# A change to a kernel

A Trainium2 kernel in Tile. Each change is traced through the code before it is run; then its result is given, and at the end why.

## The inputs

From the reference program:

~~~python
D_MODEL = 1024
BATCH = 1
SEQ = 256
DEPTH = 2
MLSTM_HEADS = 4
MLSTM_HEAD_DIM = D_MODEL // MLSTM_HEADS
MLSTM_WIDTH = MLSTM_HEADS * MLSTM_HEAD_DIM
MLSTM_CHUNK = 64
QK_CONV_WIDTH = 4
CONV_WIDTH = D_MODEL
SHORT_CONV_K = 3
D_FF = 3584
N_EXPERTS = 8
TOP_K = 2
N_DENSE = (DEPTH + 1) // 2
N_MOE = DEPTH // 2
ALPHA = (2 * DEPTH) ** 0.25
BETA = (8 * DEPTH) ** -0.25
LN_EPS = 1e-5
SPLIT_SIZES = (2 * MLSTM_WIDTH, MLSTM_WIDTH, MLSTM_WIDTH, MLSTM_HEADS, MLSTM_HEADS,
               CONV_WIDTH, CONV_WIDTH, CONV_WIDTH, D_MODEL, D_MODEL)
PROJ_WIDTH = sum(SPLIT_SIZES)
kernel_name = 'hybrid_mlstm_shortconv_moe_deepnorm'
_drawn_inputs = setup_inputs
def setup_inputs(seed: int = 0) -> dict:
    key = jax.random.key(seed)
    ks = jax.random.split(key, 20)
    f32 = jnp.float32
    nrm = lambda k, shape, scale: jax.random.normal(k, shape, f32) * scale
    D, H, W, Wc = D_MODEL, MLSTM_HEADS, MLSTM_WIDTH, CONV_WIDTH
    b_gates = jnp.concatenate(
        [nrm(ks[5], (DEPTH, H), 0.1),
         jnp.linspace(3.0, 6.0, H, dtype=f32)[None, :] + nrm(ks[6], (DEPTH, H), 0.1)], axis=-1)
    return {
        'x': nrm(ks[0], (BATCH, SEQ, D), 1.0),
        'c': nrm(ks[1], (BATCH, D), 1.0),
        'w_ada': nrm(ks[2], (DEPTH, D, 6 * D), 0.5 * D ** -0.5),
        'b_ada': nrm(ks[3], (DEPTH, 6 * D), 0.02),
        'w_in': nrm(ks[4], (DEPTH, D, PROJ_WIDTH), D ** -0.5),
        'b_gates': b_gates,
        'conv_qk': nrm(ks[7], (DEPTH, QK_CONV_WIDTH, 2 * W), QK_CONV_WIDTH ** -0.5),
        'hn_gain': 1.0 + nrm(ks[8], (DEPTH, W), 0.05),
        'conv_short': nrm(ks[9], (DEPTH, SHORT_CONV_K, Wc), SHORT_CONV_K ** -0.5),
        'w_out': nrm(ks[10], (DEPTH, D, D), BETA * D ** -0.5),
        'ln_g': 1.0 + nrm(ks[11], (DEPTH, 2, D), 0.05),
        'ln_b': nrm(ks[12], (DEPTH, 2, D), 0.02),
        'dense_w13': nrm(ks[13], (N_DENSE, D, 2 * D_FF), D ** -0.5),
        'dense_w2': nrm(ks[14], (N_DENSE, D_FF, D), BETA * D_FF ** -0.5),
        'w_router': nrm(ks[15], (N_MOE, D, N_EXPERTS), D ** -0.5),
        'moe_w13': nrm(ks[16], (N_MOE, N_EXPERTS, D, 2 * D_FF), D ** -0.5),
        'moe_w2': nrm(ks[17], (N_MOE, N_EXPERTS, D_FF, D), BETA * D_FF ** -0.5),
    }
def setup_inputs(seed=0):
    import zlib
    import numpy as np
    out = dict(_drawn_inputs(seed))
    spreads = {}
    factors = {'hn_gain': 3.098}
    for name, (base, spread) in spreads.items():
        noise = np.random.default_rng([zlib.crc32(name.encode()), seed]).standard_normal(out[name].shape)
        drawn = base * np.exp(spread * noise) if base else spread * noise
        out[name] = __import__('jax').numpy.asarray(drawn.astype(out[name].dtype))
    for name, factor in factors.items():
        out[name] = (out[name] * factor).astype(out[name].dtype)
    return out
~~~

## The kernel

This version passes the check below. Parts that the changes do not touch are left out, as marked.

~~~python
from collections import deque
from contextlib import ExitStack
import concourse.bass as bass
import concourse.tile as tile
from concourse import mybir
from concourse._compat import with_exitstack
from concourse.masks import make_identity
F32 = mybir.dt.float32
F32R = mybir.dt.float32r
BF = mybir.dt.bfloat16
I32 = mybir.dt.int32
AF = mybir.ActivationFunctionType
OP = mybir.AluOpType
AX = mybir.AxisListType
IN_ORDER = {mybir.EngineType.DVE, mybir.EngineType.Activation}
D = 1024
S = 256
H = 4
DH = 256
FF = 3584
NE = 8
KC = D // 128
STEPS = FF // 512
ALPHA = 4.0 ** 0.25
EPS = 1e-5
OFF = 1000.0
NRAW = 4
NRAW_MOE = 7
# ... lines 29 to 34 stand in the diff
SH_A, SC_A, G_A, SH_F, SC_F, G_F = range(6)
IN_GROUPS = [C_V, C_V + 512] + [C_QK + g * 512 for g in range(4)] + [
    c0 + h2 * 512 for h2 in range(2) for c0 in (C_CC, C_CX, C_CB, C_GB, C_O, C_GA)]
@with_exitstack
def trunk(ctx: ExitStack, tc: tile.TileContext, x, c, w_ada, b_ada, w_in, w_gates, b_gates, conv_qk,
          hn_gain, conv_short, w_out, ln_g, ln_b, dense_w13, dense_w2, w_router, moe_w13,
          moe_w2, out):
    nc = tc.nc
    V, A, T, G = nc.vector, nc.scalar, nc.tensor, nc.gpsimd
    const = ctx.enter_context(tc.tile_pool(name="const", bufs=1))
    wts = ctx.enter_context(tc.tile_pool(name="wts", bufs=1))
    big = ctx.enter_context(tc.tile_pool(name="big", bufs=6))
    half = ctx.enter_context(tc.tile_pool(name="half", bufs=5))
    rows = ctx.enter_context(tc.tile_pool(name="rows", bufs=1))
    small = ctx.enter_context(tc.tile_pool(name="small", bufs=2))
    before_moe = ctx.enter_context(ExitStack())
    dense = before_moe.enter_context(tc.tile_pool(name="dense", bufs=1))
    psum = ctx.enter_context(tc.tile_pool(name="psum", bufs=8, space=bass.MemoryType.PSUM))
    def bank(shape=(128, 512), name="bank"):
        return psum.tile(list(shape), F32, tag="bank", name=name)
# ... lines 55 to 58 left out
    def h4(name, dt=F32, shape=(128, 4, S)):
        return half.tile(list(shape), dt, tag="h4", name=name)
# ... lines 61 to 64 left out
        V.tensor_tensor(lo, src, hi.bitcast(F32), op=OP.subtract)
# ... lines 66 to 72 left out
    ring("raw", [wts.tile([128, 2048], F32, name=f"raw{i}") for i in range(NRAW)])
    for n in ("hi", "lo"):
        ring(n, [(wts if i < NHI_MOE else dense).tile([128, 1024], F32R, name=f"{n}{i}") for i in range(NHI)])
    def reorder(name, tiles):
# ... lines 77 to 80 left out
        t[1] = [x for x in tiles if x not in old] + [x for x in old if x in tiles]
    loads = [0]
    def load(unit_):
        src, a = unit_[0:2]
        raw = turn("raw")
        loads[0] += 1
        nc.sync.dma_start(raw, src)
        return raw.rearrange("p (a b) -> p a b", a=a)
    def convert(raw, later=False):
        a = raw.shape[1]
        hi = turn("hi").rearrange("p (a b) -> p a b", a=a)
        lo = turn("lo").rearrange("p (a b) -> p a b", a=a)
        A.copy(hi, raw)
        if not later:
            V.tensor_tensor(lo, raw, hi.bitcast(F32), op=OP.subtract)
        return (hi, lo, raw) if later else (hi, lo)
    def halves(raw):
# ... lines 98 to 106 stand in the diff
        loaded.extend((h, unit_[2], loads[0]) for h in halves(load(unit_)))
    def load_ahead(n):
        while len(loaded) < n and fits():
            load_one()
    def next_half():
        load_ahead(1)
        return convert(loaded.popleft()[0], True)
    def low(hi, lo, raw):
        V.tensor_tensor(lo, raw, hi.bitcast(F32), op=OP.subtract)
        return hi, lo, None, None
    def convert_ahead(n, least=0):
        while sum(x[0] is not None for x in made) < n or len(made) < least:
            load_ahead(1)
            if not loaded:
                break
            raw, kind, i = loaded.popleft()
            hl = (None, None) if kind == "plain" else convert(raw)
            made.append((*hl, None, None) if kind == "split" else (*hl, raw, i))
    def state():
        return [list(q) for q in (plan, loaded, made)], {k: t[0] for k, t in turns.items()}, loads[0]
    def restore(st):
        for q, old in zip((plan, loaded, made), st[0]):
            q.clear()
            q.extend(old)
        for k, n in st[1].items():
# ... lines 132 to 144 stand in the diff
    def cols(w, group, kind="split"):
        return [(w[:, group * 2 + kh, :], 4, kind) for kh in range(2)]
    def rows_of(w, u0, n=2, kind="split"):
        return [(w[:, u0 + u, :], 2, kind) for u in range(n)]
    def units_of(w):
        return w.rearrange("u p n -> p u n")
    def kview(w):
        return w.rearrange("(c p) n -> p c n", p=128)
    ident = const.tile([128, 128], F32, name="ident")
    make_identity(nc, ident)
    both = const.tile([128, 64], F32, name="both")
    V.tensor_tensor(both, ident[:, 0:64], ident[:, 64:128], op=OP.add)
    ones = const.tile([128, 128], F32, name="ones")
    V.memset(ones, 1.0)
    neghalf = const.tile([128, 1], F32, name="neghalf")
    V.memset(neghalf, -0.5)
    cT = const.tile([128, 8], F32, name="cT")
    nc.scalar.dma_start(cT, c[0].rearrange("(p j) -> p j", j=8))
    cond = const.tile([128, 8], F32, name="cond")
    A.activation(cond, cT, AF.Silu)
# ... lines 165 to 168 left out
        for d, src in srcs:
# ... lines 170 to 198 left out
    def ada_acc(l, s, hf, accs=None):
        c0 = s * D + hf * 512
        acc = accs or [dense.tile([128, 512], F32, tag=f"acc{i}", bufs=2 - i, name=f"acc{i}") for i in range(2)]
        for jh in range(2):
            raw = load((wada[l][:, (s * 2 + hf) * 2 + jh, :], 4))
# ... lines 204 to 213 left out
    def ada_col(l, s, dst, plus, hf, accs=None):
# ... lines 215 to 243 left out
    def col_tasks(l, s, plus):
        dst = small.tile([128, 8], F32, tag="adac", bufs=4, name="adac")
        tasks.extend([lambda hf=hf: ada_col(l, s, dst, plus, hf) for hf in range(2)])
        return dst
    def row_tasks(l, s):
        dst = (rows if s == G_F else dense).tile([128, D], F32, tag="g1", name="g1")
        tasks.extend([lambda hf=hf: ada_row(l, s, dst, hf) for hf in range(2)])
# ... lines 251 to 253 left out
        V.tensor_scalar(t, var, EPS, None, op0=OP.add)
        G.tensor_tensor(dst, t, neghalf, op=OP.pow)
# ... lines 256 to 290 left out
        for tb in range(2):
# ... lines 292 to 298 left out
        V.tensor_tensor(Gc, g, sc1, op=OP.mult)
        V.tensor_tensor(Bc, b, sc1, op=OP.mult)
        V.tensor_tensor(Bc, Bc, sh, op=OP.add)
        return Gc, Bc
    def affine_tile(n, m):
        return small.tile([128, 512], F32, tag="hf", bufs=2, name="hf").rearrange("p (a b) -> p a b", a=n)[:, :, 0:m]
# ... lines 305 to 311 left out
        for cc in range(4):
# ... lines 313 to 315 left out
    def h_parts(tb, q, pt, Gc, Bc, hi, lo, on_act):
        t = affine_tile(4, 128)
        for cc in range(4):
            ch = q * 4 + cc
            affine(t[:, cc], pt[:, cc], Gc[:, ch:ch + 1], Bc[:, ch:ch + 1], on_act)
        cs, s = slice(q * 4, q * 4 + 4), slice(tb * 128, tb * 128 + 128)
# ... lines 322 to 326 left out
    def tokens_first(norms, z, Gc, Bc, hi, lo, product):
        parts = list(unit())
# ... lines 329 to 354 left out
    def group_half(out_, hi, lo, kh):
        for k2, (whi, wlo) in enumerate(unit()):
            for f in range(4):
                o = out_[f // 2][:, f % 2, :]
                fs = slice(f * 128, f * 128 + 128)
                for kk in range(2):
                    k = kh * 4 + k2 * 2 + kk
                    first = k == 0 and f % 2 == 0
# ... lines 363 to 365 left out
    def group(hi, lo):
        out_ = group_banks()
# ... lines 368 to 370 left out
    def passes(o, ahi, alo, whi, wlo, start, stop):
        T.matmul(o, ahi, whi, start=start, stop=False)
        T.matmul(o, alo, whi, start=False, stop=False)
        T.matmul(o, ahi, wlo, start=False, stop=stop)
    def proj_units(y, parts, k0, ahi, alo, start, stop):
        for tb in range(2):
            ts = slice(tb * 128, tb * 128 + 128)
            for hf in range(2):
                hs = slice(hf * 512, hf * 512 + 512)
# ... lines 380 to 392 left out
        for src, dst in ((slice(4, 8), slice(0, 4)), (slice(0, 4), slice(32, 36))):
# ... lines 394 to 406 left out
        A.activation(e, e, AF.Ln, bias=1.0)
        V.scalar_tensor_tensor(f, f, 0.0, e, op0=OP.min, op1=OP.subtract)
        V.tensor_tensor_scan(bb, ones[0:4, 0:1].to_broadcast([4, S]), f, 0.0, op0=OP.mult, op1=OP.add)
        V.tensor_tensor(r, r, bb, op=OP.subtract)
        V.tensor_tensor_scan(M, r, r, 0.0, op0=OP.max, op1=OP.max)
        V.tensor_tensor(e, bb, M, op=OP.add)
# ... lines 413 to 433 left out
    def head_scores(mix, h, q, k, M, gcol):
# ... lines 435 to 439 left out
        A.activation(W, W, AF.Exp, scale=-1.0)
# ... lines 441 to 443 left out
        ps = bank()
# ... lines 445 to 453 left out
        for tb in range(2):
# ... lines 455 to 479 left out
        for tb in range(2):
# ... lines 481 to 484 left out
    def mixer(ctx, l, z, norms, Gc, Bc, xA, g1):
# ... lines 486 to 494 left out
        hi, lo = t8("h_hi", F32R), t8("h_lo", F32R)
# ... lines 496 to 521 left out
        else:
# ... lines 523 to 530 left out
            parts = tokens_first(norms, z, Gc, Bc, hi, lo, lambda tb, kh, parts: v_half(0, tb, kh, parts))
# ... lines 532 to 539 left out
        lead[0] = AHEAD
# ... lines 541 to 558 left out
        for h2 in range(2):
            i0 = 6 * h2
            b = group(hi, lo)
            cc = h4("cc")
# ... lines 563 to 567 left out
            for i in range(2):
                up = upads[0]
# ... lines 570 to 597 left out
            for i in range(2):
# ... lines 599 to 604 left out
                cs = slice(h2 * 4 + i * 2, h2 * 4 + i * 2 + 2)
# ... lines 606 to 611 left out
        lead[0] = 0
# ... lines 613 to 616 left out
        parts = two_units()
# ... lines 618 to 624 left out
    def ffn(norms, gb, Gc, Bc, l, g1):
        z = tok8("z")
        hi, lo = t8("h_hi", F32R), t8("h_lo", F32R)
        y = []
        def down(j, ghi, glo):
# ... lines 630 to 635 left out
            else:
                parts = two_units()
                convert_ahead(2)
                proj_units(y, parts, 0, ghi, glo, False, True)
        def up_tokens():
            s = h4("s", F32, (128, 2, 512))
            pas = {}
            def s_half(c0, tb, kh, parts):
# ... lines 644 to 646 left out
                for k in range(kh * 4, kh * 4 + 4):
                    whi, wlo = parts[k // 2]
# ... lines 649 to 653 left out
            parts = tokens_first(norms, z, Gc, Bc, hi, lo, lambda tb, kh, parts: s_half(0, tb, kh, parts))
# ... lines 655 to 657 left out
            ghi, glo = h4("g_hi", F32R), h4("g_lo", F32R)
# ... lines 659 to 670 left out
        for j in range(1, STEPS):
# ... lines 672 to 677 left out
            ghi, glo = h4("g_hi", F32R), h4("g_lo", F32R)
# ... lines 679 to 690 left out
    def moe(ctx, norms, gb, Gc, Bc, l, g1):
# ... lines 692 to 694 left out
        def h_out(tb, q, pt, on_act):
            for cc in range(4):
                ch = q * 4 + cc
                affine(hf[:, ch, tb * 128:tb * 128 + 128], pt[:, cc], Gc[:, ch:ch + 1], Bc[:, ch:ch + 1], on_act)
# ... lines 699 to 705 left out
        n1.rstd()
        pts = [z_turned(0, z, q) for q in range(2)]
        for q in range(2):
            h_out(0, q, pts[q], True)
        ws = [next_half() for _ in range(2)]
        n1.out(z)
        before_moe.close()
        const = ctx.enter_context(tc.tile_pool(name="mconst", bufs=1))
        small = ctx.enter_context(tc.tile_pool(name="msmall", bufs=2))
        xgs = ctx.enter_context(tc.tile_pool(name="xgs", bufs=1))
        reorder("raw", [xgs.tile([128, 2048], F32, name=f"raw_moe{i}") for i in range(NRAW_MOE - NRAW - 1)]
# ... lines 717 to 728 stand in the diff
                        channel_multiplier=-1)
        ones_b = const.tile([128, 128], BF, name="ones_b")
        V.memset(ones_b, 1.0)
        lgT = small.tile([128, S], F32, tag="ss", bufs=4, name="lgT")[0:NE]
        def logits(tb):
            pl, ts = bank(), slice(tb * 128, tb * 128 + 128)
            for k in range(KC):
                T.matmul(pl[0:NE, 0:128], wr[:, k], hf[:, k, ts], start=k == 0, stop=k == KC - 1)
            return pl
        pls = [logits(0)]
        pts = [z_turned(1, z, q) for q in range(2)]
        made.append(low(*ws[0]))
        for q in range(2):
            h_out(1, q, pts[q], q == 0)
        A.copy(lgT[:, 0:128], pls[0][0:NE, 0:128])
        pls.append(logits(1))
        made.append(low(*ws[1]))
        A.copy(lgT[:, 128:S], pls[1][0:NE, 0:128])
        pt = bank((128, 2, NE))
        for tb in range(2):
            T.transpose(pt[:, tb], lgT[:, tb * 128:tb * 128 + 128], ident[0:NE, 0:NE])
        def r8(name, n=NE, dt=F32):
            return const.tile([128, 2, n], dt, name=name)
# ... lines 752 to 763 left out
        V.tensor_tensor(mask, oh[0], oh[1], op=OP.add)
        pp = bank((128, 3, NE))
        for o, parts in ((2, ((ones_b, 0), (ones_b, 1))), (0, ((before, 0),)), (1, ((ones_b, 0), (before, 1)))):
# ... lines 767 to 778 left out
        def order():
            key = const.tile([128, NR], F32, name="key")
            V.scalar_tensor_tensor(key, cnt[:, 0:NR], float(NE), iota8[:, 0, 0:NR], op0=OP.mult, op1=OP.subtract)
            above = const.tile([128, NR, NR], F32, name="above")
# ... lines 783 to 789 left out
            def ranked(src, dst):
                t = small.tile([128, NR, NR], F32, tag="rk", bufs=1, name="rk")
                V.tensor_tensor(t, sel_r, src[:, None, 0:NR].to_broadcast([128, NR, NR]), op=OP.mult)
                V.tensor_reduce(dst, t, axis=AX.X, op=OP.add)
            eid = const.tile([128, NR], F32, name="eid")
            ranked(iota8[:, 0], eid)
            V.tensor_copy(ints[:, 0:NR], eid)
            cs = const.tile([128, NR], F32, name="cs")
            ranked(cnt, cs)
            over = const.tile([128, 3], F32, name="over")
            V.tensor_scalar(over[:, 0:1], cnt[:, NR:NE], 128.0, None, op0=OP.is_gt)
            V.tensor_scalar(over[:, 1:2], cs[:, 0:1], 192.0, None, op0=OP.is_gt)
            V.tensor_scalar(over[:, 2:3], cs[:, 1:2], 128.0, None, op0=OP.is_gt)
            most = const.tile([128, 1], F32, name="most")
            V.tensor_reduce(most, over, axis=AX.X, op=OP.max)
            heavy = const.tile([128, 1], F32, name="heavy")
            V.tensor_scalar(heavy, cs[:, 0:1], 128.0, None, op0=OP.is_gt)
            light = const.tile([128, 1], F32, name="light")
            V.tensor_scalar(light, heavy, -1.0, 1.0, op0=OP.mult, op1=OP.add)
            few = const.tile([128, 2], F32, name="few")
            for i, n in enumerate((5, 3)):
# ... lines 811 to 817 stand in the diff
                ranked(gate[:, tb], gate_r[:, tb])
            for dst, src, o0, o6 in ((pos_x, pos_r, -128.0, -64.0), (gate_x, gate_r, 0.0, 0.0)):
                V.tensor_scalar(dst, col(src, 0), o0, heavy, op0=OP.add, op1=OP.mult)
                t = small.tile([128, 2, 1], F32, tag="px", name="px")
                V.tensor_scalar(t, col(src, NR - 1), o6, light, op0=OP.add, op1=OP.mult)
                V.tensor_tensor(dst, dst, t, op=OP.add)
        bits, sets = deque(), {}
        def xset(odd):
            odd %= 2
            if odd not in sets:
                t = (big.tile([128, 2, KC, 128], F32R, tag="t8", name="x_parts1") if odd else
                     xgs.tile([128, 2, KC, 128], F32R, name="x_parts0"))
                sets[odd] = t[:, 0], t[:, 1]
# ... lines 831 to 837 stand in the diff
            Dm = small.tile([128, 2, len(blocks), 128], dt, tag="Dm", bufs=1, name="Dm")
            for tb in range(2):
                for i, pieces in enumerate(blocks):
                    w = 64 if narrow(pieces) else 128
                    for c, (pc, gc, slot) in enumerate(pieces):
                        V.tensor_scalar(Dm[:, tb, i, c * w:c * w + w], slot[:, 0:w], pc[:, tb], None, op0=OP.is_equal)
            return [Dm[:, tb].rearrange("p n s -> p (n s)") for tb in range(2)]
        def gather_z(block, odd):
            Dm, (hi, lo) = places([[block]], F32), xset(odd)
            for c2 in range(KC // 2):
                t = affine_tile(2, 128)
                cs = slice(2 * c2, 2 * c2 + 2)
                for i2 in range(2):
                    ch = 2 * c2 + i2
                    pt = bank((128, 128))
                    for tb in range(2):
                        T.matmul(pt, z[:, tb, ch * 128:ch * 128 + 128], Dm[tb], start=tb == 0, stop=tb == 1)
                    affine(t[:, i2], pt, Gc[:, ch:ch + 1], Bc[:, ch:ch + 1], i2 == 0)
                split(hi[:, cs], lo[:, cs], t)
            return Block(hi, lo, block)
        def gather(blocks, dsts, spread=True):
# ... lines 859 to 861 left out
            runs = [slice(0, n)] if len(set(pair)) == 1 else [slice(i, i + 1) for i in range(n)]
            def channel(ch):
                left[0] -= 1
                pt = bank((128, 2, n, 128))
                copy = A.copy if ch % 2 == 0 else V.tensor_copy
                for r in runs:
                    together = pair[r.start]
                    for o, h in enumerate((hhi, hlo)):
                        dst = pt[:, 0 if together else o, r].rearrange("p n s -> p (n s)")
# ... lines 871 to 873 left out
                for i, d in enumerate(dsts):
# ... lines 875 to 877 left out
                    for o in range(2):
                        copy(d[o][:, ch], pt[:, o, i])
            bits.extend([lambda ch=ch: channel(ch) for ch in range(KC)])
            if not spread:
                bits_left(0)
            out_ = []
            for pieces, d in zip(blocks, dsts):
                if narrow(pieces):
                    out_ += [Block(d[:, :, c * 64:c * 64 + 64], None, pc, left) for c, pc in enumerate(pieces)]
                else:
                    out_.append(Block(*d, pieces[0], left))
            return out_
        def back(block):
            pc, gc, slot = block
            pt = bank()
            for tb in range(2):
                t = small.tile([128, 128], F32, tag="Gt", bufs=1, name="Gt")
                V.tensor_scalar(t, slot, pc[:, tb], gc[:, tb], op0=OP.is_equal, op1=OP.mult)
                T.transpose(pt[:, tb * 128:tb * 128 + 128], t, ident)
            gs = small.tile([128, 1], F32, tag="gs", bufs=4, name="gs")
            V.tensor_reduce(gs, pt[:, 0:S], axis=AX.X, op=OP.add)
# ... lines 899 to 923 stand in the diff
                    A.activation(dst, src, AF.Silu)
                else:
                    V.tensor_tensor(dst, src, dst, op=OP.mult)
            return s
        def turned(xs, s):
            out_ = []
            for b, s_ in zip(xs, s):
                n = s_.shape[1] // 128
                pt = bank((128, n, 128))
# ... lines 933 to 939 stand in the diff
                                for p in ("hi", "lo"))
                    split(ghi, glo, pt)
# ... lines 942 to 976 stand in the diff
            bits.extend([lambda tb=tb: add(tb) for tb in range(2)])
        def bits_left(n):
            while len(bits) > n:
                bits.popleft()()
        def last_norm():
            raw = turn("raw")
            g, b = raw[:, 0:D], raw[:, D:2 * D]
            nc.sync.dma_start(g, bcast(ln_g[l, 1], D))
            nc.sync.dma_start(b, bcast(ln_b[l, 1], D))
            for tb in range(2):
                st = small.tile([128, 2, 6], F32, tag="fst", name="fst")
                r = acc[:, tb].rearrange("p (a b) -> p a b", a=2)
                for hf_ in range(2):
                    stats(st, r, hf_)
                mv, rstd = mean_rstd(st)
                for hf_ in range(2):
                    hs = slice(hf_ * 512, hf_ * 512 + 512)
                    o = acc[:, tb, hs]
                    V.scalar_tensor_tensor(o, o, mv[:, 0:1], g[:, hs], op0=OP.subtract, op1=OP.mult)
                    V.scalar_tensor_tensor(o, o, rstd, b[:, hs], op0=OP.mult, op1=OP.add)
# ... lines 997 to 999 left out
        last = NE - 1
        class Expert:
            def __init__(self, w, xs, kind="split"):
                self.w, self.xs, self.kind = w, xs, kind
                self.ys, self.bk, self.s, self.g = [], [], None, None
        def part(ex, j, what):
            if what == "down":
                if j == 0:
                    ex.ys = ybanks(ex.xs)
                down(ex.xs, j, ex.ys, ex.g)
                if j == STEPS - 1:
                    for b, y, bk in zip(ex.xs, ex.ys, ex.bk):
                        bits_left(2)
                        combine(b, y, *bk)
                return
            for b in ex.xs:
                while b.ready and b.ready[0]:
                    bits.popleft()()
            if what in ("up", "up a"):
                ex.s = up(ex.xs, None)
            if what in ("up", "up b"):
                ex.s_done = up(ex.xs, ex.s)
        def part_units(ex, j, what):
            w13, w2 = ex.w
# ... lines 1024 to 1031 stand in the diff
                out_.append((ex, j, ups[0]))
                if i:
                    out_.append((*steps[i - 1], "down"))
                out_ += [(ex, j, p) for p in ups[1:]]
            return out_ + [(*steps[-1], "down")]
        def run(parts, at):
            behind_ = []
            def turn_all():
                while behind_:
                    e, _, s = behind_.pop(0)
                    e.g = turned(e.xs, s)
            for ex, j, what in parts:
                if what == "down" and any(e is ex and i == j for e, i, _ in behind_):
                    turn_all()
                part(ex, j, what)
                background()
                turn_all()
                if what in ("up", "up b"):
                    behind_.append((ex, j, ex.s_done))
                    if j == STEPS - 3:
# ... lines 1052 to 1057 stand in the diff
        lead[0] = NHI_MOE
        order_.close()
        V.tensor_tensor(e2, m[1], m[0], op=OP.subtract)
        A.activation(e2, e2, AF.Exp)
        V.tensor_scalar(p[1], e2, 1.0, None, op0=OP.add)
        V.reciprocal(p[0], p[1])
        V.tensor_tensor(p[1], e2, p[0], op=OP.mult)
        for i in range(2):
            V.tensor_tensor(oh[i], oh[i], p[i].to_broadcast([128, 2, NE]), op=OP.mult)
        V.tensor_tensor(gate, oh[0], oh[1], op=OP.add)
        gate0 = r8("gate0")
        V.tensor_copy(gate0, gate)
        order()
        hhi, hlo = tok8("h_hi", F32R), tok8("h_lo", F32R)
        for tb in range(2):
            for q in range(2):
                pt = bank((128, 4, 128))
                for cc in range(4):
                    T.transpose(pt[:, cc], hf[:, q * 4 + cc, tb * 128:tb * 128 + 128], ident)
                ds = slice(q * 512, q * 512 + 512)
                split(hhi[:, tb, ds], hlo[:, tb, ds], pt.rearrange("p a b -> p (a b)"))
        acc = residual(z, *gb)
        regs = [nc.values_load(ints[0:1, r:r + 1], engines=[mybir.EngineType.SP], min_val=0, max_val=last)
                for r in range(NR)]
        w_r = [(dyn(moe_w13, r), dyn(moe_w2, r)) for r in regs]
        def ranked_block(r):
            return col(pos_r, r), col(gate_r, r), slots[0]
        def first_and_last():
# ... lines 1086 to 1124 stand in the diff
                for r, x in zip(rs, got):
                    ex[r].xs.append(x)
            at = {(ex[r], 2): lambda r=r: fetch([[r + 1]], [r + 1], [xset(r)]) for r in range(NR - narrow - 1)}
            rs = list(range(NR - 2, NR - narrow - 1, -1))
            if rs:
                at[ex[-1], 2] = lambda: fetch([rs[i:i + 2] for i in range(0, len(rs), 2)], rs,
                                              [x_pairs[:, i] for i in range(len(rs) // 2)])
            lead[0] = NHI_MOE
            plan.extend(u for p in order__[len(first):] for u in part_units(*p))
            run(order__, at)
# ... lines 1135 to 1143 stand in the diff
            V.memset(gate0[:, :, last:NE], 0.0)
            with tc.For_i(0, NE, 1) as e:
                one = small.tile([128, 2, NE], F32, tag="one", name="one")
                V.tensor_scalar(one, iota8, ctr, None, op0=OP.is_equal)
                pg = small.tile([128, 3, 2, 1], F32, tag="pg", name="pg")
                for i, src in enumerate((pos, gate0, gate)):
                    t = small.tile([128, 2, NE], F32, tag="one2", name="one2")
                    V.tensor_tensor(t, one, src, op=OP.mult)
                    V.tensor_reduce(pg[:, i], t, axis=AX.X, op=OP.add)
                V.tensor_scalar(ctr, ctr, 1.0, None, op0=OP.add)
                bls = [(pg[:, 0], pg[:, 1 + i], slots[i]) for i in range(2)]
                xs = gather([[bl] for bl in bls], [xset(i) for i in range(2)], False)
                ex = Expert((dyn(moe_w13, e), dyn(moe_w2, e)), xs)
                parts = [(ex, j, p) for j in range(STEPS) for p in ("up a", "up b", "down")]
                plan.extend(u for p in parts for u in part_units(*p))
                for _, j, p in parts:
                    if p == "down":
                        ex.g = turned(xs, ex.s_done)
                    if (j, p) == (STEPS - 1, "down"):
                        ex.bk = [back(bl) for bl in bls]
                    part(ex, j, p)
                bits_left(0)
# ... lines 1166 to 1172 stand in the diff
            if n == len(ways) - 1:
                ways[n]()
            else:
                with tc.If(choice < n + 1) as cond_:
                    ways[n]()
# ... lines 1178 to 1188 stand in the diff
    def mixer_units(l):
        win = units_of(w_in[l])
        return [u for group in range(len(IN_GROUPS)) for u in cols(win, group)] + rows_of(units_of(w_out[l]), 0, 4)
    def expect_start(kh):
        us = mixer_units(0)
        plan.extend([us[kh], us[2 + kh], us[4 + kh]])
        if kh == 1:
# ... lines 1196 to 1202 stand in the diff
        for s, dst, plus in ((SH_A, sh0, 0.0), (SC_A, sc0, 1.0)):
            a = h4("accs", F32, (128, 2, 512))
            parts.append(ada_col(0, s, dst, plus, hf, [a[:, 0], a[:, 1]]))
        for then in parts:
            then()
    def first_residual(z):
        xA = tok8("xA")
        V.tensor_scalar(xA, z, ALPHA, None, op0=OP.mult)
        return xA
    norms = None
    for l in range(2):
        if l == 0:
# ... lines 1215 to 1219 left out
        g1 = row_tasks(l, G_A)
# ... lines 1221 to 1233 left out
def _laid_out(inputs):
# ... lines 1235 to 1242 left out
    def up(w):
        n = w.shape[0]
        return w.reshape(n, 2, 4, 128, 2 * STEPS, 512).transpose(0, 4, 1, 3, 2, 5).reshape(n, 4 * STEPS, 128, 2048)
    def down(w):
# ... lines 1247 to 1252 left out
def kernel(**inputs):
# ... lines 1254 to 1261 left out
    for name in _INS:
        a = _np.ascontiguousarray(inputs[name])
        arrays[f"in_{name}_dram"] = a
        args.append(nc.dram_tensor(f"in_{name}_dram", a.shape, _mybir.dt.from_np(a.dtype), kind="ExternalInput").ap())
    for i, (shape, dtype) in enumerate(_OUTS):
        dt = _mybir.dt.from_np(_np.dtype(dtype))
        args.append(nc.dram_tensor(f"out_{i}_dram", shape, dt, kind="ExternalOutput").ap())
# ... lines 1269 to 1273 left out
~~~

## The check

Each version is built for the chip and then run in the instruction-level simulator with its race detector on. The run must end, and the outputs must be finite and agree with the reference within bounds. A version can fail by a data race, a semaphore race, a deadlock, NaN or inf, wrong values, a read of memory that it has not written, or a refusal by the build. The simulator fills memory that was never written with NaN and refuses most reads of bytes that still belong to an earlier tile. Tile gives a tile its slot at its first write; tiles of one tag take their slots in the order in which the code first writes them, while other ready work may be reordered; a deadlock over slots is found when the kernel is built. The race detector takes semaphore waits and drains, with what follows from them, as order. Queue order serves between TensorE's matmuls and transposes, except in the row-tile case below; on another engine it does not order a compute instruction's write after an earlier compute instruction's read, whatever the distance. It also counts as data races, when nothing orders them, two engines on one PSUM bank and 32-partition quadrant, reads included; two matmuls from different row tiles of one tiling mode into one bank and quadrant; and two Pool instructions in which different Q7 cores both read or both write the same 16 partitions, the cores being counted from each operand's start partition. A wait on an engine's compute instruction covers its earlier compute instructions. Most reads of SBUF or PSUM bytes last written under another tensor's name are refused, padding included.

## Change 1, to the kernel above

~~~diff
--- before.py
+++ after.py
@@ -29,6 +29,7 @@
 NHI = 7
 NHI_MOE = 5
 AHEAD = 4
+LAST_STEPS = 2
 NR = NE - 1
 C_QK, C_V, C_O, C_IG, C_FG = 0, 2048, 3072, 4096, 4100
 C_CB, C_CC, C_CX, C_GA, C_GB = 4104, 5128, 6152, 7176, 8200
@@ -98,9 +99,9 @@
         n = raw.shape[1] // 2
         return [raw[:, i * n:i * n + n] for i in range(2)]
     plan, loaded, made = deque(), deque(), deque()
-    using = [None]
+    using = []
     def fits():
-        live = [x[2] for x in loaded] + [x[3] for x in made if x[3]] + [x for x in using if x]
+        live = [x[2] for x in loaded] + [x[3] for x in made if x[3]] + using
         return bool(plan) and (not live or loads[0] + 1 - min(live) < len(turns["raw"][1]))
     def load_one():
         unit_ = plan.popleft()
@@ -132,13 +133,15 @@
             turns[k][0] = n
         loads[0] = st[2]
     lead = [0]
-    def unit(parts=2):
+    def unit(parts=2, hold=False):
         for _ in range(2):
             convert_ahead(0, 1)
             w = made.popleft()
-            using[0] = w[3]
+            if w[3]:
+                using.append(w[3])
             yield w[0:parts]
-            using[0] = None
+            if w[3] and not hold:
+                using.remove(w[3])
             convert_ahead(lead[0])
     def two_units():
         return [hl for _ in range(2) for hl in unit()]
@@ -717,12 +720,13 @@
                 + [big.tile([128, 2048], F32, tag="t8", name="raw_big")] + turns["raw"][1])
         iota8 = const.tile([128, 2, NE], F32, name="iota8")
         G.iota(iota8, pattern=[[0, 2], [1, NE]], base=0, channel_multiplier=0, allow_small_or_imprecise_dtypes=True)
-        slots = [const.tile([128, 128], F32, name=f"slots{i}") for i in range(3)]
+        slots = [const.tile([128, 128], F32, name=f"slots{i}") for i in range(4)]
         for i in range(2):
             G.iota(slots[i], pattern=[[1, 128]], base=128 * i - int(OFF), channel_multiplier=0,
                    allow_small_or_imprecise_dtypes=True)
-        G.iota(slots[2].rearrange("p (a b) -> p a b", a=2), pattern=[[0, 2], [1, 64]], base=-int(OFF),
-               channel_multiplier=0, allow_small_or_imprecise_dtypes=True)
+        for i, n in ((2, 64), (3, 32)):
+            G.iota(slots[i].rearrange("p (a b) -> p a b", b=n), pattern=[[0, 128 // n], [1, n]], base=-int(OFF),
+                   channel_multiplier=0, allow_small_or_imprecise_dtypes=True)
         before = const.tile([128, 128], BF, name="before")
         V.memset(before, 1.0)
         G.affine_select(before, before, pattern=[[1, 128]], compare_op=OP.is_gt, fill=0.0, base=0,
@@ -811,7 +815,12 @@
                 V.tensor_scalar(few[:, i:i + 1], cs[:, NR - n:NR - n + 1], 64.0, None, op0=OP.is_gt)
             V.scalar_tensor_tensor(few[:, 0:1], few[:, 0:1], heavy, few[:, 1:2], op0=OP.mult, op1=OP.add)
             V.scalar_tensor_tensor(few[:, 0:1], light, 3.0, few[:, 0:1], op0=OP.mult, op1=OP.add)
-            V.scalar_tensor_tensor(most, most, 5.0, few[:, 0:1], op0=OP.mult, op1=OP.add)
+            least = const.tile([128, 2], F32, name="least")
+            V.tensor_scalar(least[:, 0:1], cs[:, 0:1], 160.0, None, op0=OP.is_le)
+            V.tensor_scalar(least[:, 1:2], few[:, 0:1], 0.0, None, op0=OP.is_equal)
+            V.tensor_tensor(least[:, 0:1], least[:, 0:1], least[:, 1:2], op=OP.mult)
+            V.scalar_tensor_tensor(few[:, 0:1], few[:, 0:1], 1.0, least[:, 0:1], op0=OP.add, op1=OP.subtract)
+            V.scalar_tensor_tensor(most, most, 6.0, few[:, 0:1], op0=OP.mult, op1=OP.add)
             V.tensor_copy(ints[:, NR:NE], most)
             for tb in range(2):
                 ranked(pos[:, tb], pos_r[:, tb])
@@ -831,7 +840,10 @@
             return sets[odd]
         class Block:
             def __init__(self, hi, lo, place, ready=None):
-                self.hi, self.lo, self.place, self.side, self.ready = hi, lo, place, lo is None, ready
+                self.hi, self.lo, self.place, self.ready = hi, lo, place, ready
+                self.tiles, self.side = 128 // hi.shape[-1], lo is None
+            def fewer(self, n, slot):
+                return Block(self.hi[:, :, 0:n], None, (*self.place[0:2], slot), self.ready)
         def narrow(pieces):
             return pieces[0][2] is slots[2]
         def places(blocks, dt):
@@ -899,25 +911,43 @@
             DT = small.tile([128, S], F32, tag="DT", bufs=3, name="DT")
             V.tensor_scalar(DT, pt[:, 0:S], 0.0, None, op0=OP.is_gt)
             return gs, DT
-        def side_by_side(o, act, w, n, start, stop):
-            for c in range(2):
-                T.matmul(o[c * 64:c * 64 + 64, 0:n], act, w[:, c * n:c * n + n], start=start, stop=stop)
+        def side_by_side(b, o, act, w, start, stop):
+            p, n = 128 // b.tiles, w.shape[1] // b.tiles
+            for c in range(b.tiles):
+                T.matmul(o[c * p:c * p + p, 0:n], act, w[:, c * n:c * n + n], start=start, stop=stop)
         def activations(b):
             if b.side:
-                return small.tile([128, 256], F32, tag="ss", bufs=4, name="ss")
+                return small.tile([128, 256], F32, tag="ss", bufs=4, name="ss")[:, 0:512 // b.tiles]
             return small.tile([128, 512], F32, tag="ms", bufs=2, name="ms")
+        def over_halves(xs, n, wide, side):
+            both_ = len({b.side for b in xs}) > 1
+            kept = []
+            for i, (whi, wlo, raw) in enumerate(w for _ in range(n) for w in unit(3, both_)):
+                kept.append(raw)
+                if not xs[0].side:
+                    wide(i, whi, wlo)
+                elif not both_:
+                    side(i, raw)
+            if both_:
+                for i, raw in enumerate(kept):
+                    side(i, raw)
+                using.clear()
+                convert_ahead(lead[0])
         def up(xs, s):
             first = s is None
             s = [activations(b) for b in xs] if first else s
             srcs = [bank() for _ in xs]
-            for k2, (whi, wlo, raw) in enumerate(w for _ in range(2) for w in unit(3)):
+            def wide(k2, whi, wlo):
                 for b, src in zip(xs, srcs):
-                    for kk in range(2):
+                    for kk in range(0 if b.side else 2):
                         k = k2 * 2 + kk
-                        if b.side:
-                            side_by_side(src, b.hi[:, k], raw[:, kk], 256, k == 0, k == KC - 1)
-                        else:
-                            passes(src, b.hi[:, k], b.lo[:, k], whi[:, kk], wlo[:, kk], k == 0, k == KC - 1)
+                        passes(src, b.hi[:, k], b.lo[:, k], whi[:, kk], wlo[:, kk], k == 0, k == KC - 1)
+            def side(k2, raw):
+                for b, src in zip(xs, srcs):
+                    for kk in range(2 if b.side else 0):
+                        k = k2 * 2 + kk
+                        side_by_side(b, src, b.hi[:, k], raw[:, kk], k == 0, k == KC - 1)
+            over_halves(xs, 2, wide, side)
             for src, dst in zip(srcs, s):
                 src = src[:, 0:dst.shape[1]]
                 if first:
@@ -933,7 +963,7 @@
                 for cc in range(n):
                     T.transpose(pt[:, cc], s_[:, cc * 128:cc * 128 + 128], ident)
                 if b.lo is None:
-                    ghi, glo = small.tile([128, n, 128], F32, tag="mg", bufs=3, name="mg"), None
+                    ghi, glo = small.tile([128, 2, 128], F32, tag="mg", bufs=3, name="mg")[:, 0:n], None
                     A.copy(ghi, pt)
                 else:
                     ghi, glo = (small.tile([128, n, 128], F32R, tag=f"mg{p}", bufs=2, name=f"mg_{p}")
@@ -942,35 +972,50 @@
                 out_.append((ghi, glo))
             return out_
         def ybanks(xs):
-            return [bank() if b.side else [bank(), bank()] for b in xs]
+            return [bank() if b.side else ywide if b is xs[0] else [bank(), bank()] for b in xs]
         def down(xs, j, ys, gs_):
-            for u in range(2):
-                for kk, (whi, wlo, raw) in enumerate(unit(3)):
-                    cc, first, last_ = u * 2 + kk, j == 0 and u + kk == 0, j == STEPS - 1 and u + kk == 2
-                    for b, y, (ghi, glo) in zip(xs, ys, gs_):
-                        if b.side:
-                            side_by_side(y, ghi[:, kk, u * 64:u * 64 + 64], raw[:, 0], 512, first, last_)
-                            continue
-                        for hf_ in range(2):
-                            hs = slice(hf_ * 512, hf_ * 512 + 512)
-                            passes(y[hf_], ghi[:, cc], glo[:, cc], whi[:, 0, hs], wlo[:, 0, hs], first, last_)
-                    if bits:
-                        bits.popleft()()
+            def ends(cc):
+                return j == 0 and cc == 0, j == STEPS - 1 and cc == 3
+            def a_bit():
+                if bits:
+                    bits.popleft()()
+            def wide(cc, whi, wlo):
+                for b, y, (ghi, glo) in zip(xs, ys, gs_):
+                    for hf_ in range(0 if b.side else 2):
+                        hs = slice(hf_ * 512, hf_ * 512 + 512)
+                        passes(y[hf_], ghi[:, cc], glo[:, cc], whi[:, 0, hs], wlo[:, 0, hs], *ends(cc))
+                a_bit()
+            def side(cc, raw):
+                for b, y, (g, _) in zip(xs, ys, gs_):
+                    if b.side:
+                        n, p = g.shape[1], 128 // b.tiles
+                        side_by_side(b, y, g[:, cc % n, cc // n * p:cc // n * p + p], raw[:, 0], *ends(cc))
+                if xs[0].side:
+                    a_bit()
+            over_halves(xs, 2, wide, side)
         def next_ys():
             ys_ring.rotate(1)
             return ys_ring[0]
         def combine(b, y, gs, DT):
             ys = next_ys()
-            if b.side:
-                V.scalar_tensor_tensor(ys[:, 0], y, gs, g1_halves, op0=OP.mult, op1=OP.mult)
-            for hf_ in range(0 if b.side else 2):
-                V.scalar_tensor_tensor(ys[:, hf_], y[hf_], gs, g1[:, hf_ * 512:hf_ * 512 + 512], op0=OP.mult,
-                                       op1=OP.mult)
+            n = 1024 // b.tiles
+            if b.tiles == 4:
+                G.memset(ys, 0.0)
+            for c in range(2 if b.tiles < 4 else 4):
+                cs = slice(c * 512, c * 512 + 512) if b.tiles == 1 else slice(0, n)
+                ps = slice(c * 32, c * 32 + 32) if b.tiles == 4 else slice(0, 128)
+                src = y[c] if b.tiles == 1 else y[ps, cs]
+                dst = ys[ps, c * n // 512, c * n % 512:c * n % 512 + n] if b.tiles == 4 else ys[:, c]
+                if b.tiles == 2 and c:
+                    continue
+                g1_ = {1: g1, 2: g1_parts[:, 0], 4: g1_parts[:, 1]}[b.tiles][ps, cs]
+                V.scalar_tensor_tensor(dst, src, gs[ps], g1_, op0=OP.mult, op1=OP.mult)
             def add(tb):
                 pos_ = [bank() for _ in range(2)]
                 for hf_, po in enumerate(pos_):
-                    ps = slice(hf_ * 64, hf_ * 64 + 64) if b.side else slice(0, 128)
-                    T.matmul(po, DT[ps, tb * 128:tb * 128 + 128], ys[ps, 0 if b.side else hf_], start=True, stop=True)
+                    ps = slice(hf_ * 64, hf_ * 64 + 64) if b.tiles == 2 else slice(0, 128)
+                    T.matmul(po, DT[ps, tb * 128:tb * 128 + 128], ys[ps, 0 if b.tiles == 2 else hf_], start=True,
+                             stop=True)
                 for hf_, po in enumerate(pos_):
                     a = acc[:, tb, hf_ * 512:hf_ * 512 + 512]
                     V.tensor_tensor(a, po, a, op=OP.add)
@@ -1024,8 +1069,8 @@
             return ((cols(w13, j, ex.kind) if what in ("up", "up a") else [])
                     + (cols(w13, STEPS + j, ex.kind) if what in ("up", "up b") else [])
                     + (rows_of(w2, j * 2, 2, ex.kind) if what == "down" else []))
-        def parts_of(*exs):
-            steps = [(ex, j) for ex in exs for j in range(STEPS)]
+        def parts_of(*runs):
+            steps = [(ex, j) for ex, j0, j1 in runs for j in range(j0, j1)]
             out_ = []
             for i, (ex, j) in enumerate(steps):
                 ups = ["up"] if ex.kind == "plain" else ["up a", "up b"]
@@ -1052,6 +1097,7 @@
                         ex.bk = [back(b.place) for b in ex.xs]
                     if (ex, j) in at:
                         at[ex, j]()
+            turn_all()
             bits_left(0)
         x_last = [gather_z((col(pos, last), col(gate, last), slots[0]), 0)]
         convert_ahead(NHI_MOE)
@@ -1086,39 +1132,47 @@
             return gather([[ranked_block(0)], [(pos_x, gate_x, slots[2]), (*ranked_block(NR - 1)[0:2], slots[2])]],
                           [xset(1), x_pair])
         x_pair = h4("x_pair", F32, (128, KC, 128))
-        g1_halves = h4("g1_halves", F32, (128, 512))
+        g1_parts = h4("g1_parts", F32, (128, 2, 512))
         ys_ring = deque(h4("ys", F32, (128, 2, 512)) for _ in range(2))
         for t in ys_ring:
             G.memset(t[:, 0, 0:1], 0.0)
-        for c in range(2):
-            A.copy(g1_halves[c * 64:c * 64 + 64], g1[c * 64:c * 64 + 64, c * 512:c * 512 + 512])
+        for i, p in ((0, 64), (1, 32)):
+            for c in range(128 // p):
+                ps, n = slice(c * p, c * p + p), 8 * p
+                A.copy(g1_parts[ps, i, 0:n], g1[ps, c * n:c * n + n])
         x_pairs = big.tile([128, 2, KC, 128], F32, tag="t8", name="x_pairs")
         G.memset(x_pairs[:, 0, 0, 0:1], 0.0)
         x_first = []
-        e_last = Expert(None, x_last)
-        run(parts_of(e_last), {(e_last, 2): lambda: x_first.extend(first_and_last())})
-        e0, e6 = Expert(w_r[0], [], "both"), Expert(w_r[NR - 1], [], "plain")
-        first = [(e0, 0, "up a"), (e0, 0, "up b"), (e6, 0, "up")]
+        ywide = [bank() for _ in range(2)]
+        e_last = Expert((units_of(moe_w13[last]), units_of(moe_w2[last])), x_last)
+        run(parts_of((e_last, 0, LAST_STEPS)), {(e_last, 0): lambda: x_first.extend(first_and_last())})
+        first = [(Expert(w_r[NR - 1], [], "plain"), 0, "up"), (e_last, LAST_STEPS, "up a")]
         plan.extend(u for p in first for u in part_units(*p))
         convert_ahead(NHI_MOE)
         load_ahead(2 * NRAW_MOE)
         early = state()
+        def rest_of_last():
+            restore(early)
+            e = Expert(e_last.w, e_last.xs)
+            e.ys = list(e_last.ys)
+            return e, LAST_STEPS, STEPS
         def ranked(x_0, x_6, narrow):
-            restore(early)
+            e7 = rest_of_last()
             xs = [x_0] + [[] for _ in range(NR - 2)] + [x_6]
             ex = [Expert(w, x, "plain" if r >= NR - narrow else "split") for r, (w, x) in enumerate(zip(w_r, xs))]
             ex[0].kind = "both" if len(x_0) > 1 else "split"
-            heavy_, light_ = parts_of(*ex[:NR - narrow]), parts_of(*ex[:NR - narrow - 1:-1])
-            cost = [4 if len(e.xs) == 2 else 1 for e, _, _ in heavy_]
-            end = sum(cost) if narrow > 1 else sum(c for c, p in zip(cost, heavy_) if p[0] is ex[0])
-            order__, done, i = heavy_[0:2], sum(cost[0:2]), 2
+            heavy_ = parts_of(e7, *((e, 0, STEPS) for e in ex[:NR - narrow]))
+            light_ = parts_of(*((e, 0, STEPS) for e in ex[:NR - narrow - 1:-1]))
+            cost = [3 if len(e.xs) == 2 else 1 for e, _, _ in heavy_]
+            end = sum(cost) if narrow > 1 else sum(c for c, p in zip(cost, heavy_) if p[0] in (e7[0], ex[0]))
+            order__, done, i = [], 0, 0
             for n, p in enumerate(light_):
                 order__.append(p)
-                while p[2] == "down" and i < len(heavy_) and done * len(light_) < end * (n + 2):
+                while (p[2] == "down" or not n) and i < len(heavy_) and done * (len(light_) - 4) <= end * n:
                     order__.append(heavy_[i])
                     done, i = done + cost[i], i + 1
             order__ += heavy_[i:]
-            assert [(w_r.index(e.w), j, p) for e, j, p in order__[0:3]] == [(w_r.index(e.w), j, p) for e, j, p in first]
+            assert [p[1:] for p in order__[0:2]] == [p[1:] for p in first] and order__[0][0] is ex[-1]
             def fetch(blocks, rs, dsts):
                 got = gather([[(*ranked_block(r)[0:2], slots[2 if r >= NR - narrow else 0]) for r in b]
                               for b in blocks], dsts)
@@ -1135,9 +1189,12 @@
             assert not plan and not made and not loaded
             last_norm()
         def general():
+            e7 = rest_of_last()
             for q in (plan, loaded, made):
                 q.clear()
-            using[0] = None
+            parts = parts_of(e7)
+            plan.extend(u for p in parts for u in part_units(*p))
+            run(parts, {})
             lead[0] = 0
             ctr = const.tile([128, 1], F32, name="ctr")
             V.memset(ctr, 0.0)
@@ -1166,7 +1223,8 @@
             last_norm()
         x0, xx, x6 = x_first
         choice = nc.values_load(ints[0:1, NR:NE], min_val=0, max_val=9)
-        ways = [lambda: ranked([x0, xx], [x6], 5), lambda: ranked([x0, xx], [x6], 3),
+        ways = [lambda: ranked([x0, xx.fewer(32, slots[3])], [x6], 5),
+                lambda: ranked([x0, xx], [x6], 5), lambda: ranked([x0, xx], [x6], 3),
                 lambda: ranked([x0, xx], [x6], 1), lambda: ranked([x0], [x6], 3),
                 lambda: ranked([x0], [xx, x6], 1), general]
         def choose(n):
@@ -1178,11 +1236,11 @@
                 with cond_.Else():
                     choose(n + 1)
         choose(0)
-    def layer_units(w13, w2, parts=False):
+    def layer_units(w13, w2, parts=0):
         w13, w2 = units_of(w13), units_of(w2)
-        out_ = []
-        for j in range(STEPS + 1):
-            a, b = (cols(w13, j), cols(w13, STEPS + j)) if j < STEPS else ([], [])
+        out_, n = [], parts or STEPS
+        for j in range(n + 1):
+            a, b = (cols(w13, j), cols(w13, STEPS + j)) if j < n else ([], [])
             d = rows_of(w2, j * 2 - 2) if j else []
             out_ += a + d + b if parts else a + b + d
         return out_
@@ -1196,7 +1254,7 @@
             plan.extend(us[6:])
             plan.extend(layer_units(dense_w13, dense_w2))
             plan.extend(mixer_units(1))
-            plan.extend(layer_units(moe_w13[NE - 1], moe_w2[NE - 1], True))
+            plan.extend(layer_units(moe_w13[NE - 1], moe_w2[NE - 1], LAST_STEPS))
     sh0, sc0 = (small.tile([128, 8], F32, tag="adac", bufs=4, name="adac") for _ in range(2))
     def cond_half(hf):
         parts = []
~~~

### Trace

1. Hunks in order.
- `LAST_STEPS = 2`: new constant.
- `using` becomes a list that can hold several ids, read by `fits()`.
- `unit(parts, hold)` can keep raw ids in `using`.
- `slots` gets a fourth tile, an iota of period 32.
- `least` and `most * 6.0` give six ways.
- `Block.tiles`, `Block.fewer`.
- `side_by_side` over `b.tiles` column tiles; `over_halves` moves side matmuls after the wide ones; raw ring, tag "bank", tag "ss".
- `mg` is allocated as [128,2,128] and sliced.
- `ybanks` returns `ywide`; `down` goes through `over_halves`; `combine` handles 4 tiles with `G.memset(ys)`.
- `parts_of` takes step ranges.
- `run` ends with `turn_all()`.
- `g1_parts` [128,2,512]; `ywide` takes two banks; expert 7 is split into steps 0-1 before the branch and 2-6 inside it; new ordering loop.
- `general()` finishes expert 7 first.
- `ways` gains the `fewer(32, slots[3])` way.
- `layer_units` takes a step count; the plan uses `LAST_STEPS`.

2. Choice index. Old code: heavy gives few = 0, 1, 2 and light gives 3, 4. New: few + 1 - least, where least = (cs0 <= 160) and (few == 0). Light has few >= 3, so least = 0 and the values are 4, 5. Heavy gives 0 to 3. These match `ways[0..5]`, and index 6 is `general`. With `most` = 1 the value is 6 + 0..5, at most 11, against `max_val=9`. That needs an overflow plus light plus a count above 64; mean load is 512/8 = 64, so the overflow is unlikely for these inputs.

3. Plan against use before the branch. `layer_units(..., 2)` gives a0, b0, a1, d0, b1, d1. `parts_of((e_last,0,2))` gives up a0, up b0, up a1, down0, up b1, down1, which is the same order. At down1 `behind_` holds step 1, so `turn_all()` runs first. The hook `(e_last, 0)` fires after up b0 and queues 8 bits. Down0 and down1 call `a_bit()` four times each, and `bits_left(0)` closes the run in any case.

4. Order assert, with `narrow` = 5. `light_` has 5·14 = 70 parts. At n = 0 the light "up" goes first; 0 <= 0 admits `heavy_[0]` = (e7, 2, "up a"); then 1·66 <= 0 is false. This matches `first`. For `narrow` = 1, `len(light_) - 4` = 10, with the same start and `ex[-1]` first. The kinds of the early units ("plain", then "split") agree too.

5. Does holding raws exhaust the ring? The ring has 7 - 4 - 1 = 2 new tiles, plus `raw_big`, plus 4 old ones: 7 raws. A "both" part holds 2 loads. `fits()` needs loads + 1 - min(live) < 7. If lookahead stops, `loaded` and `made` still hold every later half already loaded, so `convert_ahead(0, 1)` finds one. `using` carries each id twice, once per half; the unheld path removes one per append and the held path runs `using.clear()`. Generators are run to exhaustion in `over_halves`, so no id is left behind.

6. hi/lo ring under `over_halves`. Wide matmuls are traced as each half is yielded, as before. Side matmuls read only `raw`, which `using` protects from reload until `using.clear()`. For xs = [xx, x6] both are side, so `both_` is false and `side(i, raw)` runs at once.

7. `ywide` and accumulation. `start` comes from `ends(0)` at j = 0, before the branch. Inside, e7 starts at j = 2, so `j == 0` never reallocates and `e.ys = list(e_last.ys)` is used with `start=False`. No other tile shares those banks, so the bits stay set. e7's combine at j = 6 reads `ywide` on VectorE. Expert 0's down0 with `start=True` is traced after it: heavy order is (e0,0,up a), (e7,6,down), (e0,0,up b), (e0,1,up a), (e0,0,down). The `ys` multiplication in `combine` is emitted at once, not deferred. `back` runs at j = 4, inside the branch, so `bk` is set. Tracked dependencies on the one tile order the overwrite.

8. Bank count. `ywide` keeps 2 of 8 slots through every branch. In the ranked ways: e0's side y takes 1, a light y takes 1 or 2, `srcs` up to 2, and `pos_` 2 briefly. Old code had 2 banks for the wide y as well, so the long-lived peak is 2 + 1 + 1 = 4, leaving 4 for short-lived tiles. In `general`, xs[0] uses `ywide`, xs[1] 2 banks and `srcs` 2: total 6, plus transposes. No cycle over slots follows from the printed lines. `ywide` written on both sides of `tc.If` and in `For_i` is new for PSUM; `acc` crosses the same way in SBUF, and each `If` block is scheduled as a unit.

9. Four-tile up. `xx.hi` is `d[:, :, 0:64]`; `fewer` keeps columns 0:32, slots 128..159, enough when cs0 <= 160. tiles = 4, p = 32, n = 128. Outputs are `src[c*32:c*32+32, 0:128]` at partitions 0, 32, 64, 96. The Trainium skill, TensorE page, allows column tiles at these four starts; each `start=True` clears only its own quadrant. The activation tile is 128 columns wide and is fully written.

10. Four-tile down. `turned`: n = 1, `g[f, 0, c*32+slot]` holds features c·128+f. `g[:, cc % 1, cc*32:cc*32+32]` picks feature block cc, matching w2 half cc. For tiles = 2: `g[:, cc%2, cc//2*64]` equals the old kk, u. The y output is 256 columns per quadrant, D columns c·256 onward, which matches `g1_parts[ps, 1, 0:256]`, written with n = 8·32.

11. Four-tile combine. dst: c=0 `ys[0:32,0,0:256]`, c=1 `ys[32:64,0,256:512]`, c=2 `ys[64:96,1,0:256]`, c=3 `ys[96:128,1,256:512]`; the rest is zero from `G.memset(ys, 0.0)`. The full 128-row matmul with DT (period 32 from `slots[3]`) then sums correctly. Operands `gs[ps]` and `g1_` share the start partition; only `src` is PSUM. The memset covers partitions 0-127, so each Q7 core keeps its own 16. `back` with period 32: positions 128..159 map to `pos_x` offsets 0..31, and the rest match no value of `slots[3]`.

12. tiles = 2: c=0 writes `ys[:, 0]` with `g1_parts[:, 0]`, fully written; c=1 only slices and skips. tiles = 1 matches the old code. Tag "h4": `x_pair`, `g1_parts` and two `ys` make 4 of 5 slots at 4 KiB each, unchanged. `slots[3]` adds 512 bytes; the SBUF total cannot be formed.

13. Short-lived tags. "ss" (4): e0's side s, `s_done`, and a light s give at most 3 to 4. "mg" (3): e0's side g and a light g; in the [xx, x6] way 2. "DT" (3) under the new interleave: e7's DT from j = 4 and a light DT overlap, e0's two come much later; each is freed by `add` bits. With e0's two plus one light, a second light `back` could come before the first light's bits are popped, but `a_bit()` pops four per down and three light downs lie between.

14. Weighing. No fault follows with certainty from the printed lines. Possible ones, in order: a build refusal or slot deadlock from the banks held across `tc.If`, then "DT"/"mg" pressure, then the column tile at partition 96. The riskiest new access is the `start=False` accumulation into `ywide` inside the branch, closed by `e.ys = list(e_last.ys)` with the `start=True` of `ends(0)` at j = 0. The forecast is a pass.

Verdict before the run: it passes the check (chance of passing: 62 in 100).

### Result

The version passed the check. It also gave the right result on a Trainium2 chip.

## Why change 1 passed

A near version deadlocked:

~~~text
DeadlockException: Deadlock detected!
Tile bank_43427 (needed by I-43397, BassTileLoopBlock from kernel.py::1202) is waiting for a slot of tag 'bank' (without tag= or offset=, a tile's tag is its name) of pool 'psum' (bufs=8); only 2 of that tag's slots are held (by bank_8211, bank_8212), but this control-flow block can't start until as many are free as its body uses.
If the tiles on a line above must be live at the same time, raise bufs= for their tag or give some of them another tag.
  line 1326, in kernel: with _tile.TileContext(nc) as tc:
~~~

From that version to this one (the hunks that bear on the fault; 7 others are left out):

~~~diff
--- before.py
+++ after.py
@@ -973,5 +973,5 @@
             return out_
         def ybanks(xs):
-            return [bank() if b.side else [bank(), bank()] for b in xs]
+            return [bank() if b.side else ywide if b is xs[0] else [bank(), bank()] for b in xs]
         def down(xs, j, ys, gs_):
             def ends(cc):
@@ -1144,8 +1144,8 @@
         G.memset(x_pairs[:, 0, 0, 0:1], 0.0)
         x_first = []
+        ywide = [bank() for _ in range(2)]
         e_last = Expert((units_of(moe_w13[last]), units_of(moe_w2[last])), x_last)
-        last_parts = parts_of(e_last)
-        run(last_parts[0:LAST_PARTS], {(e_last, 1): lambda: x_first.extend(first_and_last())})
-        first = [(Expert(w_r[NR - 1], [], "plain"), 0, "up"), last_parts[LAST_PARTS]]
+        run(parts_of((e_last, 0, LAST_STEPS)), {(e_last, 0): lambda: x_first.extend(first_and_last())})
+        first = [(Expert(w_r[NR - 1], [], "plain"), 0, "up"), (e_last, LAST_STEPS, "up a")]
         plan.extend(u for p in first for u in part_units(*p))
         convert_ahead(NHI_MOE)
@@ -1155,6 +1155,6 @@
             restore(early)
             e = Expert(e_last.w, e_last.xs)
-            e.ys, e.bk, e.s, e.s_done, e.g = list(e_last.ys), list(e_last.bk), e_last.s, e_last.s_done, e_last.g
-            return e
+            e.ys = list(e_last.ys)
+            return e, LAST_STEPS, STEPS
         def ranked(x_0, x_6, narrow):
             e7 = rest_of_last()
~~~

The weak place is the PSUM tag "bank" (`bufs=8`) once expert 7's accumulation stays open across `tc.If`: two banks are held from before the branch, and `general()` starts its loop block while slots are short. The near version deadlocked when built. The message states the rule: a control-flow block "can't start until as many are free as its body uses". It names two held slots, `bank_8211` and `bank_8212`; expert 7's two y banks, handed on through `list(e_last.ys)`, are the only tiles of that tag that the printed lines carry into the branch. That leaves 8 - 2 = 6.

There, `ybanks` gave each wide block `[bank(), bank()]`. The two wide blocks in the `tc.For_i(0, NE, 1)` body keep 4 y banks live, and `srcs` adds 2, which already fills the 6; `turned`, `back` and `add` allocate more under the same tag. The message does not print how many slots the body uses.

The line that keeps this version right is `ywide if b is xs[0]`, with `ywide = [bank() for _ in range(2)]` made before the branch. The loop's first block reuses the two held banks and only its second block allocates 2 y banks. Before the change, expert 7 was combined before the branch, so its y banks were not carried in. A version with only this line added is not run.

The trace in hindsight. Step 8 decided it: it counted `ywide` as 2 of 8 slots and saw that xs[0] reuses them in `general`, total 6. It counted live tiles only; the message's condition on when a loop block can start was not in it. Step 14 put a slot deadlock from the banks held across `tc.If` first among the possible faults, though it named the `start=False` accumulation the riskiest access.

Step 2 asks too much for a value above `max_val=9`: an overflow with light already gives 6 + 4 = 10, and the further count above 64 is needed only for 11.

The build settles the slot doubts over "bank", "DT" and "mg", and the column tile at partition 96 builds. Which way these inputs take is not shown. Step 2's "unlikely" overflow was a guess from the mean load; step 8's likeness to `acc` rested on builder behaviour; step 13 left its "DT" count loose.

To carry over. When a change keeps PSUM tiles of a tag live across `tc.If` into a `tc.For_i` block whose body does not use them, subtract the held slots from `bufs` and count the tiles of that tag that the loop body uses against the rest. Check whether the body reuses the held tiles or allocates new ones.
